# A change to a kernel

A Trainium2 kernel in raw Bass. Each change is traced through the code before it is run; then its result is given, and at the end why.

## The inputs

From the reference program:

~~~python
D_MODEL = 1024
BATCH = 1
SEQ = 2048
DEPTH = 1
DEC_BATCH = 8
DEC_SEQ = 8
PAST_LEN = 16384
PAGE_SIZE = 128
N_META = 16
HEAD_DIM = 64
ATT_HEADS = D_MODEL // HEAD_DIM
KV_HEADS = ATT_HEADS // 4
GQA_GROUP = ATT_HEADS // KV_HEADS
ATT_WIDTH = ATT_HEADS * HEAD_DIM
KV_WIDTH = KV_HEADS * HEAD_DIM
WINDOW = 128
ATT_SCALE = HEAD_DIM ** -0.5
ML_HEADS = 4
ML_WIDTH = D_MODEL
ML_DHEAD = ML_WIDTH // ML_HEADS
CHUNK = 128
ROPE_THETA = 10000.0
RMS_EPS = 1e-6
IN_WIDTHS = (ATT_WIDTH, KV_WIDTH, KV_WIDTH, ATT_WIDTH, ML_WIDTH, ML_WIDTH, ML_WIDTH, ML_WIDTH, ML_WIDTH, ML_HEADS, ML_HEADS, D_MODEL, D_MODEL)
N_IN = sum(IN_WIDTHS)
F_GATE_OFF = sum(IN_WIDTHS[:10])
kernel_name = "hybrid_swa_sink_mlstm_gated_merge_step"
_drawn_inputs = setup_inputs
def setup_inputs(seed: int = 0) -> dict:
    key = jax.random.key(seed)
    ks = jax.random.split(key, 20)
    f32 = jnp.float32
    x_prompt = jax.random.normal(ks[0], (BATCH, SEQ, D_MODEL), f32)
    x_sample = jax.random.normal(ks[1], (DEC_BATCH, DEC_SEQ, D_MODEL), f32)
    cache_win_k = jax.random.normal(ks[2], (DEPTH, DEC_BATCH, WINDOW, KV_HEADS, HEAD_DIM), f32)
    cache_win_v = jax.random.normal(ks[3], (DEPTH, DEC_BATCH, WINDOW, KV_HEADS, HEAD_DIM), f32)
    cache_meta_k = jax.random.normal(ks[4], (DEPTH, DEC_BATCH, N_META, KV_HEADS, HEAD_DIM), f32)
    cache_meta_v = jax.random.normal(ks[5], (DEPTH, DEC_BATCH, N_META, KV_HEADS, HEAD_DIM), f32)
    state_C = 0.05 * jax.random.normal(ks[6], (DEPTH, DEC_BATCH, ML_HEADS, ML_DHEAD, ML_DHEAD), f32)
    state_n = 0.1 * jnp.abs(jax.random.normal(ks[7], (DEPTH, DEC_BATCH, ML_HEADS, ML_DHEAD), f32))
    state_m = jax.random.normal(ks[8], (DEPTH, DEC_BATCH, ML_HEADS), f32)
    meta_tokens = jax.random.normal(ks[9], (N_META, D_MODEL), f32)
    g_pre = 1.0 + 0.05 * jax.random.normal(ks[10], (DEPTH, D_MODEL), f32)
    w_in = jax.random.normal(ks[11], (DEPTH, D_MODEL, N_IN), f32) * (D_MODEL ** -0.5)
    b_in = 0.02 * jax.random.normal(ks[12], (DEPTH, N_IN), f32)
    b_in = b_in.at[:, F_GATE_OFF:F_GATE_OFF + ML_HEADS].add(jnp.linspace(3.0, 6.0, ML_HEADS, dtype=f32))
    sinks = 0.5 * jax.random.normal(ks[13], (DEPTH, ATT_HEADS), f32)
    w_pa = jax.random.normal(ks[14], (DEPTH, ATT_WIDTH, D_MODEL), f32) * (ATT_WIDTH ** -0.5)
    w_pb = jax.random.normal(ks[15], (DEPTH, ML_WIDTH, D_MODEL), f32) * (ML_WIDTH ** -0.5)
    w_out = jax.random.normal(ks[16], (DEPTH, D_MODEL, D_MODEL), f32) * (D_MODEL ** -0.5)
    g_post = 1.0 + 0.05 * jax.random.normal(ks[17], (DEPTH, D_MODEL), f32)
    return {"x_prompt": x_prompt, "x_sample": x_sample,
            "cache_win_k": cache_win_k, "cache_win_v": cache_win_v,
            "cache_meta_k": cache_meta_k, "cache_meta_v": cache_meta_v,
            "state_C": state_C, "state_n": state_n, "state_m": state_m,
            "meta_tokens": meta_tokens, "g_pre": g_pre, "w_in": w_in, "b_in": b_in, "sinks": sinks,
            "w_pa": w_pa, "w_pb": w_pb, "w_out": w_out, "g_post": g_post}
def setup_inputs(seed=0):
    import zlib
    import numpy as np
    out = dict(_drawn_inputs(seed))
    spreads = {}
    factors = {'sinks': 8.0}
    for name, (base, spread) in spreads.items():
        noise = np.random.default_rng([zlib.crc32(name.encode()), seed]).standard_normal(out[name].shape)
        drawn = base * np.exp(spread * noise) if base else spread * noise
        out[name] = __import__('jax').numpy.asarray(drawn.astype(out[name].dtype))
    for name, factor in factors.items():
        out[name] = (out[name] * factor).astype(out[name].dtype)
    return out
~~~

## The kernel

This version passes the check below. Parts that the changes do not touch are left out, as marked.

~~~python
from contextlib import ExitStack
import numpy as np
import concourse.bass as bass
from concourse import mybir
F32 = mybir.dt.float32
F32R = mybir.dt.float32r
ACT = mybir.ActivationFunctionType
ALU = mybir.AluOpType
AX_X = mybir.AxisListType.X
P = 128
D = 1024
KT = D // P
# ... lines 13 to 20 left out
KVH = 4
# ... lines 22 to 26 left out
MD = 256
# ... lines 28 to 42 left out
C_IF = C_ZM + D
C_GA = C_IF + 2 * MH
C_GB = C_GA + D
# ... lines 46 to 150 left out
    slot = staged(k, c)
# ... lines 152 to 180 left out
def prelude(nc, k):
    with ExitStack() as ctx:
# ... lines 183 to 186 left out
        def sem(name):
            return k.sem(name)
# ... lines 189 to 366 left out
        def _(dve):
# ... lines 368 to 433 left out
            link(V.memset(k.vaug[:, :, MD:MD + 1], 1.0))
# ... lines 435 to 527 left out
def mlstm(nc, k):
    A, B, C = 0, 2 * MD, 4 * MD
    with ExitStack() as ctx:
# ... lines 531 to 534 left out
        def sem(name):
            return k.sem(name)
# ... lines 537 to 540 left out
        to = sb("ml_to", [P, MD])
# ... lines 542 to 549 left out
        wqk = sb("ml_wqk", [P, P])
# ... lines 551 to 561 left out
        p_s, p_n, p_u = pb("ml_ps"), pb("ml_pn"), [pb("ml_pu0"), pb("ml_pu1")]
        proj_a, proj_b, proj_c = sem("proj_a"), sem("proj_b"), sem("proj_c")
        qk_ready, vo_ready, z_ready = sem("qk_ready"), sem("vo_ready"), sem("z_ready")
# ... lines 565 to 569 left out
        kw_ready, n_done, u_done, um_done = sem("kw_ready"), sem("n_done"), sem("u_done"), sem("um_done")
# ... lines 571 to 591 left out
        def prepared(n):
            unit, part = (n - 1) // 3, (n - 1) % 3
            if n < 1 or unit >= N_PASS * KH:
                return ()
            return range(N_PAIR * unit + 2 * part, N_PAIR * unit + (2, 4, 7)[part])
        def split_plan(h, t, part):
# ... lines 598 to 601 left out
            return [((proj_a, proj_b, proj_c)[c // 4], NT * (h + 1), k.ML[h] + 10 + c)
                    for c in plan.get((t, part), ()) if c < chunks]
        def load_bias(eng, h):
            for i, c in enumerate((C_QM, C_KM, C_VM, C_OM, C_ZM)):
                eng.dma_start(bias[:, h % 2, i * MD:(i + 1) * MD],
                              k.b_in[0:1, c + h * MD:c + (h + 1) * MD].to_broadcast([P, MD])).then_inc(bias_in[h % 2], 16)
        @block.sync
        def _(sp):
            load_bias(sp, 0)
# ... lines 611 to 621 left out
            def store_prep(c):
                unit = c // N_PAIR
                sp.wait_ge(prep_lo, c + 1)
                sp.dma_start(k.w_split[unit // KH, PREP[c % N_PAIR], :, :, unit % KH, :],
                             prep_split[:, c % 2].bitcast(F32)).then_inc(prep_out[c % 2], 16)
            load_prep(0)
            def slot(h, t, n, u, half):
                if isinstance(t, int) and t == 0:
                    if h + 1 < MH:
                        if h >= 1:
                            sp.wait_ge(z_ready, NT * h)
                        load_bias(sp, h + 1)
# ... lines 634 to 637 left out
                for c in prepared(n - 1):
                    store_prep(c)
                    if c % N_PAIR == N_PAIR - 1 and c + 1 < N_PAIR * N_PASS * KH:
                        load_prep(c // N_PAIR + 1)
# ... lines 642 to 681 left out
            for s in prep_out:
                sp.wait_ge(s, 16 * N_PAIR * N_PASS * KH // 2)
        @block.scalar
        def _(act):
# ... lines 686 to 724 left out
            def splits(h, t, part):
                for block_free, count, c in split_plan(h, t, part):
# ... lines 727 to 734 left out
        def _(pool):
# ... lines 736 to 749 left out
            def prepare(c):
                G = nc.gpsimd
                unit, i = c // N_PAIR, c % N_PAIR
# ... lines 753 to 758 left out
                elif slot == T3:
# ... lines 760 to 764 left out
                elif slot == T4:
# ... lines 766 to 776 left out
        def _(dve):
# ... lines 778 to 780 left out
            def evict_a(h, n):
                dve.wait_ge(bias_in[h % 2], 80 * (h // 2 + 1))
                dve.wait_ge(proj_a, n + 1)
# ... lines 784 to 787 left out
            def evict_b(h, n, u):
                dve.wait_ge(proj_b, n + 1)
# ... lines 790 to 792 left out
                V.tensor_tensor(k.vaug[:, u, 0:MD], p_b[:, 0:MD], bias[:, h % 2, B:B + MD], ALU.add)
                V.tensor_tensor(o[:, u], p_b[:, MD:2 * MD], bias[:, h % 2, B + MD:C], ALU.add).then_inc(vo_ready, 1)
            def evict_c(h, n, u):
                dve.wait_ge(proj_c, n + 1)
                V.tensor_tensor(z[:, u], p_c[:, 0:MD], bias[:, h % 2, C:C + MD], ALU.add).then_inc(z_ready, 1)
            evict_a(0, 0)
            evict_b(0, 0, 0)
            evict_c(0, 0, 0)
            def slot(h, t, n, u, half):
                tile0 = isinstance(t, int) and t == 0
                last = isinstance(t, int) and t == NPT
                more = not (last and h == MH - 1)
                hn = h + 1 if last else h
                tc = bass.ds(t, 1)
                if more:
                    evict_a(hn, n + 1)
# ... lines 809 to 811 left out
                if not is_first(n, 1):
                    dve.wait_ge(n_done, n)
                    dve.wait_ge(wexp_ready, n)
                V.tensor_tensor(qat[:, :, :], qkt[:, 0:JD, :], rows[:, u, 1, :].unsqueeze(1).to_broadcast([P, JD, P]),
                                ALU.mult).then_inc(qat_ready, 1)
                V.scalar_tensor_tensor(out=wlog[:, :], in0=rows[:, u, 0, :], scalar=k.g_col[:, h, tc],
                                       in1=k.lmask[:, 0 if tile0 else 1, :], op0=ALU.add,
                                       op1=ALU.min).then_inc(wlog_ready, 1)
                if tile0:
                    dve.wait_ge(qat_ready, n + 1)
                    dve.wait_ge(qz_clear, 1)
                    V.tensor_copy(own_rows, qat[:, :, S0:P].rearrange("p j (b t) -> p b j t", t=DT)).then_inc(qz_ready, 1)
                    if h:
                        dve.wait_ge(nout_ready, 2 * (h - 1) + 1)
                    V.tensor_copy(cs[:, :, :, MD], n0_head(h)).then_inc(ncol_ready, 1)
                if more:
                    evict_b(hn, n + 1, 1 - u)
                dve.wait_ge(tanh_ready, n + 1)
                V.scalar_tensor_tensor(out=zo[:, :], in0=to[:, :], scalar=1.0, in1=z[:, u], op0=ALU.add,
                                       op1=ALU.mult).then_inc(zo_ready, 1)
                dve.wait_ge(s_done, n + 1)
                dve.wait_ge(wexp_ready, n + 1)
                V.scalar_tensor_tensor(out=wqk[:, :], in0=p_s[:, 2 * P:3 * P], scalar=MD ** -0.5, in1=wexp[:, :],
                                       op0=ALU.mult, op1=ALU.mult).then_inc(wqk_ready, 1)
                dve.wait_ge(zo_ready, n + 1)
# ... lines 837 to 844 stand in the diff
                    dve.wait_ge(um_done, h + 1)
# ... lines 846 to 851 stand in the diff
                dve.wait_ge(den_step, 3 * n + 1)
                V.tensor_tensor(den[:, 1:2], p_n[:, MD:MD + 1], den[:, 0:1], ALU.max).then_inc(den_step, 1)
                dve.wait_ge(den_step, 3 * n + 2)
                V.reciprocal(den[:, 2:3], den[:, 1:2]).then_inc(den_step, 1)
                dve.wait_ge(den_step, 3 * n + 3)
                dve.wait_ge(gate_ready, n + 1)
                if not is_first(n, 1):
                    dve.wait_ge(y_tr, n)
                V.scalar_tensor_tensor(out=y[:, :], in0=p_n[:, 0:MD], scalar=den[:, 2:3], in1=gate[:, :],
                                       op0=ALU.mult, op1=ALU.mult).then_inc(y_ready, 1)
                if tile0:
                    for b in range(NB):
                        c = NB * h + b
                        for j in range(JD):
                            dve.wait_ge(us_done if j else us_half, c + 1)
                            V.scalar_tensor_tensor(out=cs[:, b, j, :], in0=cs[:, b, j, :],
                                                   scalar=k.al_smp[:, b, h:h + 1], in1=p_u[j][:, 0:MD + 1],
                                                   op0=ALU.mult, op1=ALU.add).then_inc(cs_ready if j else cs_half, 1)
                    dve.wait_ge(cs_half, NB * (h + 1))
                    dve.wait_ge(cs_ready, NB * (h + 1))
                    V.tensor_copy(nout_head(h), cs[:, :, :, MD]).then_inc(nout_ready, 1)
# ... lines 873 to 888 left out
            def splits(h, t, part):
                for block_free, count, c in split_plan(h, t, part):
# ... lines 891 to 896 left out
        def _(pe):
# ... lines 898 to 910 left out
            def block_a(h, n, u, new, between=None):
                proj_ab(h, n, u, p_a, A, 2 * MD, proj_a, qk_ready, 4 if new else None, between)
            def block_b(h, n, u, new, between=None):
                proj_ab(h, n, u, p_b, B, 2 * MD, proj_b, vo_ready, 8 if new else None, between)
# ... lines 915 to 925 left out
            def slot(h, t, n, u, half):
                tile0 = isinstance(t, int) and t == 0
                last = isinstance(t, int) and t == NPT
                more = not (last and h == MH - 1)
                hn = h + 1 if last else h
                if more:
                    block_a(hn, n + 1, 1 - u, last, (lambda j: state_updates(h, j)) if t == 1 else None)
                if t == 1:
                    pe.sem_inc(u_done, 1)
                if not is_first(n, 1):
                    y_transposed(n - 1)
                    pe.wait_ge(qkt_ready, n)
                pe.wait_ge(qk_ready, n + 1)
                for j in range(2 * JD):
                    q = T.transpose(p_t[:, j * P:(j + 1) * P], qk[:, j * P:(j + 1) * P], k.ident[:, :])
                q.then_inc(qk_tr, 1)
                if more:
                    block_b(hn, n + 1, 1 - u, last, (lambda j: sample_rows(h, n, j - 3)) if tile0 else None)
                pe.wait_ge(qkt_ready, n + 1)
                if not is_first(n, 1):
                    pe.wait_ge(wqk_ready, n)
# ... lines 947 to 952 stand in the diff
                    block_c(hn, n + 1, 1 - u, last, (lambda j: sample_rows(h, n, 5 + j) if j < 3 else None) if tile0 else None)
                pe.wait_ge(wqk_ready, n + 1)
                pe.wait_ge(vo_ready, n + 1)
                if not is_first(n, 1):
                    pe.wait_ge(y_ready, n)
                if tile0:
                    mixed_tile(h, n, u)
                    return
                pe.wait_ge(qat_ready, n + 1)
                pe.wait_ge(c_ready, n)
                for j in range(JD):
                    T.matmul(p_n[:, 0:MD + 1], qat[:, j, :], cn[:, h % 2, j, :], start=(j == 0), stop=False)
                T.matmul(p_n[:, 0:MD + 1], wqk[:, :], k.vaug[:, u, :], start=False, stop=True).then_inc(n_done, 1)
                pe.wait_ge(kw_ready, n + 1)
                pe.wait_ge(cs_ready, NB * (h + 1))
                for j in range(JD):
                    q = T.matmul(p_u[j][:, 0:MD + 1], kw[:, j * P:(j + 1) * P], k.vaug[:, u, :], start=True, stop=True)
                q.then_inc(u_done, 1)
            def sample_rows(h, n, b):
                if not 0 <= b < NB:
                    return
                if b == 0:
                    pe.wait_ge(qz_ready, h + 1)
                    pe.wait_ge(ncol_ready, h + 1)
                    pe.wait_ge(cs_in, 16 * NB * (h + 1))
                    if h:
                        pe.wait_ge(y_ready, n)
# ... lines 980 to 988 stand in the diff
                for j in range(JD):
# ... lines 990 to 995 stand in the diff
                pe.wait_ge(kwz_ready, c + 1)
                for j in range(JD):
                    if b == 0:
                        pe.wait_ge(c_ready, n + 1)
                    else:
                        pe.wait_ge(cs_ready if j else cs_half, c)
                    T.matmul(p_u[j][:, 0:MD + 1], kwz[S0:P, b, j * P:(j + 1) * P], k.vaug[S0:P, n % 2, :],
                             start=True, stop=True).then_inc(us_done if j else us_half, 1)
            all_steps(MH, slot)
            pe.wait_ge(y_ready, last_n + 1)
            pe.wait_ge(yt_ready, last_n)
            for j in range(JD):
                q = T.transpose(p_c[:, MD + j * P:MD + (j + 1) * P], y[:, j * P:(j + 1) * P], k.ident[:, :])
            q.then_inc(y_tr, 1)
            pe.wait_ge(qkt_ready, last_n + 1)
            pe.wait_ge(nout_ready, 2 * MH)
            for j in range(JD):
                q = T.transpose(p_t[0:NB * MH + MH, j * P:(j + 1) * P], nout[:, j, :], k.ident[:, :])
            q.then_inc(n_tr, 1)
def attention(nc, k):
# ... lines 1016 to 1019 left out
    with ExitStack() as ctx:
# ... lines 1021 to 1024 left out
        def sem(name):
            return k.sem("at_" + name)
# ... lines 1027 to 1081 left out
        proj_a, proj_b = sem("proj_a"), sem("proj_b")
# ... lines 1083 to 1093 left out
        waited, early_in = sem("waited"), sem("early_in")
# ... lines 1095 to 1097 left out
        last_m = KVH * NT - 1
# ... lines 1099 to 1104 left out
        def _(sp):
            def load_bias(a):
                for c, width, at in ((C_QA, W, QC), (C_KA, HD, KC), (C_VA, HD, VC), (C_ZA, W, ZC)):
                    src = k.b_in[0:1, c + a * width:c + (a + 1) * width]
                    sp.dma_start(bias[:, a % 2, at:at + width], src.to_broadcast([P, width])).then_inc(bias_in, 16)
            load_bias(0)
# ... lines 1111 to 1124 left out
            sp.dma_start(perm[:, :, :, :], k.c_perm).then_inc(cache_in, 16)
            def y_dram(a, t):
                if isinstance(t, int):
                    return k.y_t[t, :, JD * a:JD * (a + 1), :]
                return k.y_t[bass.ds(t, 1), :, JD * a:JD * (a + 1), :].rearrange("o p j n -> (o p) j n")
            def slot(a, t, m, u, half):
                nxt = isinstance(t, int) and t >= NPT - 1
                load_h(sp, k, BASE + m + 2, u, t - (NPT - 1) + (a + 1) // KVH if nxt else t + 2, True)
                if isinstance(t, int) and t == 0 and a + 1 < KVH:
                    sp.wait_ge(z_ready, m + 1)
                    sp.wait_ge(qkv_ready, m + 1)
                    load_bias(a + 1)
                if isinstance(t, int) and t == 0 and a + 1 < KVH:
                    for c in range(STG):
                        load_chunk(sp, k, k.AT[a] + 5 + c)
                if not is_first(m, 1):
                    prev = (a - 1, NPT) if isinstance(t, int) and t == 0 else (a, t - 1)
                    sp.wait_ge(yt_ready, m)
                    sp.dma_start(y_dram(*prev), yt[:, 1 - u]).then_inc(y_out[1 - u], 16)
                if isinstance(t, int) and t == 0 and a + 1 == KVH:
                    sp.wait_ge(k.w_lo_ready, len(k.chunks))
# ... lines 1146 to 1152 stand in the diff
                    sp.wait_ge(kvo_ready, 4 * a + 2)
                    for j, (om, osm) in enumerate(((k.o_p_mk, k.o_s_wk), (k.o_p_mv, k.o_s_wv))):
                        sp.dma_start(om[0, 0, :, a], kvo[0:NMETA, j]).then_inc(kv_out, 16)
                        for b in range(NB):
                            sp.dma_start(osm[0, b, WIN - DT:, a], kvo[S0 + DT * b:S0 + DT * (b + 1), j]).then_inc(kv_out, 16)
                    if a + 1 < KVH:
                        load_chunk(sp, k, k.AT[a] + 5 + STG)
                if isinstance(t, int) and t == NPT:
                    sp.wait_ge(kvo_ready, 4 * a + 4)
                    for j, o in enumerate((k.o_p_wk, k.o_p_wv)):
                        sp.dma_start(o[0, 0, :, a], kvo[:, j]).then_inc(kv_out, 16)
# ... lines 1164 to 1175 stand in the diff
        def _(pool):
            nc.gpsimd.memset(vs[:, :, :], 0.0).then_inc(setup, 1)
            nc.gpsimd.memset(kt[:, :], 0.0).then_inc(setup, 1)
            nc.gpsimd.memset(smm[:, :, :], 0.0).then_inc(setup, 1)
            pool.wait_ge(setup, 3)
            def keep_v(a, t, m, u):
                pool.wait_ge(qkv_ready, m + 1)
                if not is_first(m, 1):
                    pool.wait_ge(o_done, m)
                if isinstance(m, int) and m % NT == 0 and m:
                    pool.wait_ge(kvo_ready, 4 * a)
                v = qkv[:, VC:ZC]
                nc.gpsimd.tensor_tensor(vs[:, key_slot(a, u), :], v, k.ones[:, 0:HD], ALU.mult).then_inc(v_ready, 1)
            keep_v(0, 0, 0, 0)
            def slot(a, t, m, u, half):
                last = isinstance(t, int) and t == NPT
                tile0 = isinstance(t, int) and t == 0
                if not (is_last(t) and a == KVH - 1):
                    pool_split_h(nc, k, BASE + m + 2, u, (proj_a, m + 1))
                if tile0 or last:
# ... lines 1196 to 1206 left out
        def _(act):
            def slot(a, t, m, u, half):
                tile0 = isinstance(t, int) and t == 0
# ... lines 1210 to 1214 left out
                if not (is_last(t) and a == KVH - 1):
                    act_split_h(nc, k, BASE + m + 2, u, 16 * ((BASE // 2) + half + 2), (proj_a, m + 1))
# ... lines 1217 to 1220 left out
                if not tile0:
# ... lines 1222 to 1241 left out
                if tile0:
                    samples(a)
                    splits(a, t)
            def splits(a, t):
                if isinstance(t, int) and t in (0, NPT - 1) and a + 1 < KVH:
                    if t == 0:
                        act.wait_ge(proj_a, NT * a + 1)
# ... lines 1249 to 1269 left out
            act.wait_ge(y_tr, last_m + 1)
            act.wait_ge(y_out[last_m % 2], 16 * (last_m // 2))
            nc.scalar.activation(yt[:, last_m % 2], p_b[:, W:2 * W].rearrange("p (j c) -> p j c", c=P),
                                 ACT.Copy, scale=0.5).then_inc(yt_ready, 1)
        @block.vector
        def _(dve):
            V = nc.vector
            def evict_a(a, m):
                dve.wait_ge(proj_a, m + 1)
# ... lines 1279 to 1309 left out
            def evict_z(a, m, u):
                dve.wait_ge(bias_in, 64 * (a + 1))
                dve.wait_ge(proj_b, m + 1)
# ... lines 1313 to 1325 left out
            def slot(a, t, m, u, half):
                tile0 = isinstance(t, int) and t == 0
                last = isinstance(t, int) and t == NPT
                more = not (last and a == KVH - 1)
# ... lines 1330 to 1336 left out
                if tile0:
                    V.tensor_copy(kt[:, 0:NMETA], p_t[:, 2 * P:2 * P + NMETA])
                V.tensor_copy(kt[:, NMETA + ks * P:NMETA + (ks + 1) * P], p_t[:, 2 * P:3 * P]).then_inc(kt_ready, 1)
                if not tile0:
                    splits(a, t)
                if tile0:
# ... lines 1343 to 1360 left out
                if tile0:
# ... lines 1362 to 1366 left out
                if more:
# ... lines 1368 to 1375 left out
                if tile0:
# ... lines 1377 to 1388 left out
                if more:
# ... lines 1390 to 1397 left out
                if tile0:
# ... lines 1399 to 1438 left out
        def _(pe):
# ... lines 1440 to 1446 left out
            def block_b(a, m, u, new):
# ... lines 1448 to 1451 left out
                project(nc, p_b[:, 0:W], k.h_hi[:, u], k.h_lo[:, u], k, attn_base(a) + ZC, W).then_inc(proj_b, 1)
            def block_a(a, m, u):
                ready(a, m, u, qkv_ready)
                project(nc, p_a[:, 0:ZC], k.h_hi[:, u], k.h_lo[:, u], k, attn_base(a), ZC).then_inc(proj_a, 1)
# ... lines 1456 to 1463 left out
            def slot(a, t, m, u, half):
                tile0 = isinstance(t, int) and t == 0
                last = isinstance(t, int) and t == NPT
                more = not (last and a == KVH - 1)
                an = a + 1 if last else a
                pe.wait_ge(rot_ready, 2 * m + 2)
                if not is_first(m, 1):
                    pe.wait_ge(kt_ready, m)
                    pe.wait_ge(pt_ready, (GRP + 1) * m)
                    pe.wait_ge(smp_dve, DVE_N * (a if tile0 else a + 1))
# ... lines 1474 to 1477 left out
                if more:
# ... lines 1479 to 1487 left out
                if tile0:
# ... lines 1489 to 1491 left out
                if more:
                    block_a(an, m + 1, 1 - u)
                if not is_first(m, 1):
                    pe.wait_ge(y_ready, m)
                    if more:
# ... lines 1497 to 1501 left out
                if tile0:
# ... lines 1503 to 1509 left out
                for g in range(GRP):
                    pe.wait_ge(pt_ready, (GRP + 1) * m + g + 1)
                    o = p_o[:, g * HD:(g + 1) * HD]
                    T.matmul(o, pt[:, g, 0:P], vs[:, 0, :], start=(g == 0), stop=False,
                             skip_group_check=True)
                    T.matmul(o, pt[:, g, P:2 * P], vs[:, 1, :], start=False, stop=False, skip_group_check=True)
                pe.wait_ge(pt_ready, (GRP + 1) * (m + 1))
                last_o = T.matmul(p_o[:, 0:W], ptm[:, :], vm[:, a % 2, :], start=False, stop=True, skip_group_check=True)
                last_o.then_inc(o_done, 1)
                if tile0:
                    samples(a, m, u)
            def samples(a, m, u):
# ... lines 1522 to 1549 left out
                for i in range(2):
# ... lines 1551 to 1553 left out
                    T.matmul(o[:, cols], spt[:, i, P:2 * P], vmeta[:, kc], start=True, stop=False, skip_group_check=True)
                    T.matmul(o[:, cols], spt[:, i, 2 * P:], vs[:, key_slot(a, m % 2), :], start=False, stop=False,
                             skip_group_check=True)
                    for b in range(4):
                        q = T.matmul(o[32 * b:32 * b + 32, cols], spt[:, i, 32 * b:32 * b + 32],
                                     vwin[:, 4 * i + b, kc], start=False, stop=(b == 3), skip_group_check=True)
# ... lines 1560 to 1562 left out
                    for i in range(2):
                        q = T.matmul(p_s[0][:, g * HD:(g + 1) * HD], perm[:, i, g, :], os[:, i, :], start=(i == 0),
                                     stop=(i == 1))
                q.then_inc(smp_pe, 1)
            run_steps(pe, KVH, slot)
            pe.wait_ge(y_ready, last_m + 1)
            pe.wait_ge(yt_ready, last_m)
            y_transposed(last_m)
LW = 512
KH = KT // 2
NA = 4
N_PASS = 5
GA, PA, GB, PB, OUT = range(N_PASS)
N_ITEM = 1 + NPT // 2
N_PAIR_ITEMS = N_ITEM - 1
N_SINGLE, N_PAIR = 4, 7
N_PROD = N_SINGLE + N_PAIR * N_PAIR_ITEMS
Q_ALL = N_PASS * N_PROD
G_ALL = N_PASS * N_ITEM
B11, T1, T2, B21, T3, B22, T4 = range(7)
PREP = (B11, T1, B21, T3, B22, T2, T4)
# ... lines 1584 to 1589 stand in the diff
RAW_OF = {B11: R11, T1: R11, T2: R11, B21: R21, T3: R12, B22: R22, T4: R21}
SINGLE_SLOT = (T3, B22, B11, B21)
P1, P5, P6, P2, P7, P3, P4 = range(7)
STORING = (GA, PA, GB, OUT)
SCALING = (PA, PB, OUT)
GATING = (GA, GB)
def place(q):
    s, j = q // N_PROD, q % N_PROD
    i = min(j // N_PAIR, N_PAIR_ITEMS)
    return s, i, j - N_PAIR * i
def first_product(g):
    return g // N_ITEM * N_PROD + N_PAIR * (g % N_ITEM)
def is_single(g):
    return g % N_ITEM == N_PAIR_ITEMS
def begins(q):
    if 0 <= q < Q_ALL:
        s, i, j = place(q)
        return N_ITEM * s + i if j == 0 else None
    return G_ALL if q == Q_ALL else None
def pairs_before(g):
    return g - g // N_ITEM
# ... lines 1611 to 1621 left out
def block_slots():
    at, spare = [list(range(N_PAIR))], [N_PAIR, N_PAIR + 1]
    for s in range(1, N_PASS):
        old = at[-1]
        at.append([old[FORMER[b]] if b in FORMER else spare[(B11, T1).index(b)] for b in range(N_PAIR)])
        spare = [old[B11], old[B21]]
    return at
SLOT_AT = block_slots()
# ... lines 1630 to 1632 left out
    if slot in SINGLE_SLOT:
# ... lines 1634 to 1636 left out
    if slot in FORMER:
        return last_use(s - 1, FORMER[slot])
    return last_use(s - 2, (B11, B21)[(B11, T1).index(slot)]) if s > 1 else None
def load_count(s, slot):
    at = SLOT_AT[s][slot]
    return (64 if at == 6 else 32) * sum(SLOT_AT[r].count(at) for r in range(1, s + 1))
def load_begins(s, slot, part):
    if slot in FORMER:
        return first_product(N_ITEM * s) + LOAD_AT[slot][part]
    return first_product(N_ITEM * (s - 1) + 2) + 2 * (slot == T1) + part
def load_block(eng, k, s, slot, part, w_rest, landed):
    at = SLOT_AT[s][slot]
    src, rows = k.w_split[s, slot, :, part], slice(KH * part, KH * (part + 1))
    if at == 6:
        for i in range(2):
            eng.dma_start(k.w_all[:, i, rows, 2 * LW:W_COLS].bitcast(F32),
                          src[:, :, i * (LW // 2):(i + 1) * (LW // 2)]).then_inc(landed, 16)
    elif 2 <= at < 6:
        eng.dma_start(k.w_all[:, at % 2, rows, (at // 2 - 1) * LW:(at // 2) * LW].bitcast(F32), src).then_inc(landed, 16)
    else:
        eng.dma_start((k.w_early[:, at, part] if at < 2 else w_rest[:, at - 7, part]).bitcast(F32), src).then_inc(landed, 16)
def tail(nc, k):
    with ExitStack() as ctx:
# ... lines 1660 to 1663 left out
        def sem(name):
            return k.sem("tl_" + name)
        w_rest = sb("w", [P, 2, 2, KH, LW], F32R)
        raw = [k.h_raw, sb("raw", [P, 2, KT, P])]
        sums = sb("sums", [P, 4, KH, P])
        t1 = sb("t1", [P, LW])
        u2 = sb("u2", [P, LW])
        p5 = sb("p5", [P, LW])
        p7 = sb("p7", [P, LW])
        c = sb("c", [P, 2, D])
        e = sb("e", [P, 4, D])
        bias = sb("bias", [P, D + LW])
        small = sb("small", [P, 8])
        eps, ss, sd, rstd = small[:, 0:1], small[:, 1:3], small[:, 3:5], small[:, 5:7]
        db = bias[:, D:]
        mt = bias[:, 0:D].rearrange("p (j n) -> p j n", n=P)
        gpost, junk = e[:, 2], e[:, 3]
        c_single = e[:, 2]
        bank_x, bank_y, bank_z = [pb("x0"), pb("x1")], [pb("y0"), pb("y1")], [pb("z0"), pb("z1")]
        bank_t = [pb("t0"), pb("t1")]
        w_in = [sem(f"w_in{i}") for i in range(N_SLOT)]
        raw_in = [sem("raw_in0"), sem("raw_in1")]
        sums_ready, a_hi, a_lo, prod = sem("sums_ready"), sem("a_hi"), sem("a_lo"), sem("prod")
# ... lines 1687 to 1692 stand in the diff
        tanh_ready = [sem("tanh0"), sem("tanh1")]
        merged = [sem("merged0"), sem("merged1")]
        mt_tr, mt_ready, mt_out = sem("mt_tr"), sem("mt_ready"), [sem("mt_out0"), sem("mt_out1")]
        bias_in, db_ready, gpost_in, eps_set = sem("bias_in"), sem("db_ready"), sem("gpost_in"), sem("eps_set")
        ss_ready, sd_ready, rstd_ready, normed = sem("ss_ready"), sem("sd_ready"), sem("rstd_ready"), sem("normed")
        block = ctx.enter_context(nc.Block())
        def raw_block(g, row, half):
            return raw[g % 2][:, row, half * KH:(half + 1) * KH, :]
        def raw_count(g):
            return 16 * (g // 2 + g % 2)
        def a_part(q, part):
            return k.a_all[:, part, RING[q % NA]]
        def w_row(at, part, t):
            if at < 2:
                return k.w_early[:, at, part, t, :]
            if at < 6:
                return k.w_all[:, at % 2, KH * part + t, (at // 2 - 1) * LW:(at // 2) * LW]
            if at == 6:
                return k.w_all[:, :, KH * part + t, 2 * LW:W_COLS]
            return w_rest[:, at - 7, part, t, :]
# ... lines 1713 to 1733 left out
            if row == 1 or g // N_ITEM <= PB:
                return g - 2 if is_single(g - 1) else g - 1
            return g - 1
        def c_free(eng, g, row):
            if is_single(g) and g // N_ITEM < PB:
                if g > N_ITEM:
                    wait_stored(eng, g - N_ITEM, row)
                return
            h = row_before(g, row)
            if h < 0:
                return
            if h // N_ITEM == OUT:
                eng.wait_ge(scaled[row], row_uses(SCALING, h, row))
            elif h // N_ITEM in STORING:
                wait_stored(eng, h, row)
            else:
                eng.wait_ge(mt_tr, row_order(h, row) + 1)
        @block.sync
        def _(sp):
            def load_weights(s, slot, part):
# ... lines 1754 to 1759 stand in the diff
                    for y_out in k.at_y_out:
                        sp.wait_ge(y_out, 16 * KVH * NT // 2)
                if s == OUT:
                    sp.wait_ge(mt_out[0], 16 * (row_order(g, n - 1) + 1))
                    sp.wait_ge(mt_out[1], 16 * (row_order(g, n - 1) + 1))
                src = (k.h_t[t:t + n], k.y_t[t:t + n, :, 0:KT], k.h_t[t:t + n], k.y_t[t:t + n, :, KT:2 * KT],
                       k.m_t[t:t + n])[s]
                sp.dma_start(raw[g % 2][:, 0:n], src.rearrange("a p j n -> p a j n")).then_inc(raw_in[g % 2], 16)
            def load_bias(col):
                sp.dma_start(bias[:, 0:D], k.b_in[0:1, col:col + D].to_broadcast([P, D])).then_inc(bias_in, 16)
            def load_e(g, row):
                s, t, n = g // N_ITEM, tile_rows(g)[row], row_uses(SCALING, g, row)
                if s == OUT and g % N_ITEM:
                    wait_stored(sp, g - 1, row)
                elif n > 1:
                    sp.wait_ge(scaled[row], n - 1)
                if s == OUT:
                    if t == 0:
                        sp.dma_start(e[S0:P, 0], k.x_sample.rearrange("b t d -> (b t) d")).then_inc(e_in[0], 16)
                    else:
# ... lines 1780 to 1788 left out
                sp.dma_start(e[:, 2 + row], k.pa_t[tile_rows(g)[row]]).then_inc(e_in[2 + row], 16)
            def store(g, row):
                s, t = g // N_ITEM, tile_rows(g)[row]
                if s in GATING:
                    sp.wait_ge(tanh_ready[row], row_uses(GATING, g, row))
                    sp.dma_start((k.ga_t if s == GA else k.gb_t)[t], c_row(g, row)).then_inc(stored(g, row), 16)
                elif s == PB:
                    for j in range(2):
                        sp.wait_ge(mt_ready, 2 * row_order(g, row) + j + 1)
                        sp.dma_start(k.m_t[t, :, j * KH:(j + 1) * KH], mt[:, j * KH:(j + 1) * KH]).then_inc(mt_out[j], 16)
                else:
                    sp.wait_ge(scaled[row], row_uses(SCALING, g, row))
                    if s == PA:
                        sp.dma_start(k.pa_t[t], c_row(g, row)).then_inc(stored(g, row), 16)
                    elif t == 0:
                        sp.dma_start(k.o_y_s.rearrange("b t d -> (b t) d"), e[S0:P, row]).then_inc(c_out[row], 16)
                    else:
                        sp.dma_start(k.o_y_p[0, (t - 1) * P:t * P], e[:, row]).then_inc(c_out[row], 16)
            def begun(q):
                g = begins(q)
                return g if g is not None and 0 < g < G_ALL else None
# ... lines 1810 to 1817 stand in the diff
                        for part in range(2):
                            if q == load_begins(s, slot, part):
                                load_weights(s, slot, part)
                g = begun(q + 3)
                if g is not None and g + 1 < G_ALL:
                    sp.wait_ge(a_lo, split_count(first_product(g)))
                    load_raw(g + 1)
                if q == first_product(N_ITEM * PA + 1):
                    sp.wait_ge(c21_ready, N_PAIR_ITEMS)
                    sp.wait_ge(u2b_ready, N_PAIR_ITEMS)
                    sp.wait_ge(c11_ready, N_ITEM)
                    sp.wait_ge(c12_ready, N_ITEM)
                    load_bias(C_GB)
                if q == first_product(N_ITEM * OUT) + 2:
                    sp.wait_ge(merged[0], N_ITEM)
                    sp.dma_start(gpost, k.g_post.to_broadcast([P, D])).then_inc(gpost_in, 16)
                g = begun(q + 6)
                if g is not None and g // N_ITEM in (PA, PB) and g % N_ITEM == 0:
                    load_e(g, 0)
                g = begun(q)
                if g is not None and (g // N_ITEM in (PA, PB) and g % N_ITEM or g == N_ITEM * OUT):
# ... lines 1839 to 2158 left out
                    g = begins(q - 1 - 2 * row)
                    if g and row < len(tile_rows(g - 1)) and (g - 1) // N_ITEM == OUT:
                        norm_row(g - 1, row)
        @block.tensor
        def _(pe):
            T = nc.tensor
            def transposes(g, row):
                pe.wait_ge(merged[row], row_uses((PB,), g, row))
                if row_order(g, row):
                    pe.wait_ge(mt_ready, 2 * row_order(g, row))
                for j in range(KT):
                    last = T.transpose(bank_t[j // KH][:, (j % KH) * P:(j % KH + 1) * P], c[:, row, j * P:(j + 1) * P],
                                       k.ident[:, :])
                last.then_inc(mt_tr, 1)
            def bank_of(bank, at):
                return bank[:, :].rearrange("p (c n) -> p c n", c=2) if at == 6 else bank[:, :]
            def product(q):
                s, i, j = place(q)
                g = N_ITEM * s + i
                par, m = g % 2, pairs_before(g)
                slot = SINGLE_SLOT[j] if is_single(g) else j
# ... lines 2180 to 2187 stand in the diff
                    bank, fresh = (bank_z if j < 2 else bank_x)[par], j in (0, 2)
                    if j == 0:
                        pe.wait_ge(c12_ready, g - 1)
                    if j == 2:
                        pe.wait_ge(c11_ready, g - 1)
                else:
                    bank = {P1: bank_x, P2: bank_x, P5: bank_z, P3: bank_z, P6: bank_y, P7: bank_y, P4: bank_y}[j][par]
                    fresh = j in (P1, P5, P6, P7)
                    if j == P1 and g > 1:
                        pe.wait_ge(c11_ready, g - 1)
                    elif j == P5 and g > 1:
                        pe.wait_ge(c12_ready, g - 1)
                    elif j == P6 and g > 0 and pairs_before(g - 1) > 0:
                        pe.wait_ge(c21_ready, pairs_before(g - 1))
                    elif j == P2:
                        pe.wait_ge(t1_ready, m + 1)
                    elif j == P7:
                        pe.wait_ge(u2_ready, m + 1)
                    elif j == P3:
                        pe.wait_ge(p5_ready, m + 1)
                    elif j == P4:
                        pe.wait_ge(p7_ready, m + 1)
                for t in range(KH):
                    hi, lo = a_part(q, 0)[:, t, :], a_part(q, 1)[:, t, :]
                    T.matmul(bank_of(bank, at), hi, w_row(at, 0, t), start=fresh and t == 0, stop=False,
                             skip_group_check=True)
                    T.matmul(bank_of(bank, at), hi, w_row(at, 1, t), start=False, stop=False, skip_group_check=True)
                    last = T.matmul(bank_of(bank, at), lo, w_row(at, 0, t), start=False, stop=t == KH - 1,
                                    skip_group_check=True)
# ... lines 2217 to 2219 left out
                for row in range(2):
                    g = begins(q - 1 - 2 * row)
                    if g and row < len(tile_rows(g - 1)) and (g - 1) // N_ITEM == PB:
                        transposes(g - 1, row)
def hybrid_layer(nc, k):
    with ExitStack() as ctx:
        def sb(name, shape, dt=F32):
            return ctx.enter_context(nc.sbuf_tensor(name, shape, dt))
        def sem(name):
            return ctx.enter_context(nc.semaphore(name))
        k.sem = sem
        k.chunks, k.ML, k.AT = all_chunks()
        k.landed, slot_total = [], [0] * (2 * STG)
        for c, (m, _, _) in enumerate(k.chunks):
            slot_total[stage_slot(k, c)] += 32 if m == "kv" else 16
            k.landed.append(slot_total[stage_slot(k, c)])
        k.h_t = nc.dram_tensor("h_t", [NT, P, KT, P], F32).ap()
        k.y_t = nc.dram_tensor("y_t", [NT, P, 2 * KT, P], F32).ap()
        k.rows_t = nc.dram_tensor("rows_t", [MH * NT, 2, P], F32).ap()
        k.ga_t = nc.dram_tensor("ga_t", [NT, P, D], F32).ap()
# ... lines 2240 to 2246 stand in the diff
        k.ident = sb("ident", [P, P])
        with nc.sbuf_tensor("stage", [P, STG, KT, P], F32) as k.stage, nc.sbuf_tensor("prep_raw", [P, 4, LW], F32) as k.prep_raw:
            pass
        k.w_early = sb("w_early", [P, 2, 2, KH, LW], F32R)
        k.w_all = sb("w_all", [P, 2, KT, W_COLS], F32R)
        k.w_hi, k.w_lo = k.w_all[:, 0], k.w_all[:, 1]
        k.h_raw = sb("h_raw", [P, 2, KT, P])
        k.a_all = sb("a_all", [P, 2, NA, KH, P], F32R)
        k.h_hi = k.a_all[:, 0].rearrange("p (u i) j n -> p u (i j) n", u=2)
        k.h_lo = k.a_all[:, 1].rearrange("p (u i) j n -> p u (i j) n", u=2)
        k.stage_landed = [sem(f"stage_landed{i}") for i in range(2 * STG)]
        k.w_hi_ready = sem("w_hi_ready")
        k.w_lo_ready = sem("w_lo_ready")
        k.h_in = [sem("h_in0"), sem("h_in1")]
        k.h_hi_ready = sem("h_hi_ready")
        k.h_lo_ready = sem("h_lo_ready")
        k.ones_set = sem("ones_set")
        mixers(nc, k)
        nc.clear_and_free_semaphores(k.mixer_sems)
        nc.all_engine_barrier()
        tail(nc, k)
def scan_and_mlstm(nc, k):
    with ExitStack() as ctx:
# ... lines 2270 to 2279 left out
        k.vaug = sb("vaug", [P, 2, MD + 1])
# ... lines 2281 to 2292 left out
    k.sem = mixer_sem
# ... lines 2294 to 2299 left out
    k.sem = stage_sem
_INS = ["x_prompt", "x_sample", "cache_win_k", "cache_win_v", "cache_meta_k", "cache_meta_v", "state_C", "state_n",
        "state_m", "meta_tokens", "g_pre", "w_in", "b_in", "sinks", "w_pa", "w_pb", "w_out", "g_post"]
_OUTS = [("y_p", (1, SEQ, D)), ("y_s", (NB, DT, D)), ("p_wk", (1, 1, WIN, KVH, HD)), ("p_wv", (1, 1, WIN, KVH, HD)),
         ("p_mk", (1, 1, NMETA, KVH, HD)), ("p_mv", (1, 1, NMETA, KVH, HD)), ("p_c", (1, 1, MH, MD, MD)),
         ("p_n", (1, 1, MH, MD)), ("p_m", (1, 1, MH)), ("s_wk", (1, NB, WIN, KVH, HD)), ("s_wv", (1, NB, WIN, KVH, HD)),
         ("s_c", (1, NB, MH, MD, MD)), ("s_n", (1, NB, MH, MD)), ("s_m", (1, NB, MH))]
class Shared:
    def __init__(self, ins, outs):
# ... lines 2309 to 2327 left out
        self.o_p_mv, self.o_p_c, self.o_p_n, self.o_p_m, self.o_s_wk = (
            outs["p_mv"], outs["p_c"], outs["p_n"], outs["p_m"], outs["s_wk"])
# ... lines 2330 to 2346 left out
~~~

## The check

Each version is built for the chip and then run in the instruction-level simulator with its race detector on. The run must end, and the outputs must be finite and agree with the reference within bounds. A version can fail by a data race, a semaphore race, a deadlock, NaN or inf, wrong values, a read of memory that it has not written, or a refusal by the build. The simulator fills memory that was never written with NaN and refuses most reads of bytes that still belong to an earlier tile. The race detector takes semaphore waits and drains, with what follows from them, as order. Queue order serves between TensorE's matmuls and transposes, except in the row-tile case below; on another engine it does not order a compute instruction's write after an earlier compute instruction's read, whatever the distance. It also counts as data races, when nothing orders them, two engines on one PSUM bank and 32-partition quadrant, reads included; two matmuls from different row tiles of one tiling mode into one bank and quadrant; and two Pool instructions in which different Q7 cores both read or both write the same 16 partitions, the cores being counted from each operand's start partition. A wait on an engine's compute instruction covers its earlier compute instructions. Most reads of SBUF or PSUM bytes last written under another tensor's name are refused, padding included.

## Change 1, to the kernel above

~~~diff
--- before.py
+++ after.py
@@ -837,8 +837,6 @@
                 V.scalar_tensor_tensor(out=gate[:, :], in0=tz[:, :], scalar=1.0, in1=zo[:, :], op0=ALU.add,
                                        op1=ALU.mult).then_inc(gate_ready, 1)
                 splits(h, t, "c")
-                if more:
-                    evict_c(hn, n + 1, 1 - u)
                 if tile0:
                     if h >= 2:
                         dve.wait_ge(c_out, 16 * (h - 1))
@@ -846,6 +844,8 @@
                     for j in range(JD):
                         q = V.tensor_copy(cn[:, h % 2, j, :], p_u[j][:, 0:MD + 1])
                     q.then_inc(c_ready, 1)
+                if more:
+                    evict_c(hn, n + 1, 1 - u)
                 dve.wait_ge(n_done, n + 1)
                 V.tensor_scalar(den[:, 0:1], p_n[:, MD:MD + 1], -1.0, k.em_col[:, h, tc], ALU.mult,
                                 ALU.max).then_inc(den_step, 1)
@@ -947,6 +947,8 @@
                 for j in range(JD):
                     q = T.matmul(p_s[:, 2 * P:3 * P], qkt[:, JD + j, :], qkt[:, j, :], start=(j == 0), stop=(j == JD - 1))
                 q.then_inc(s_done, 1)
+                if tile0:
+                    meta_state(h, n, u)
                 if more:
                     if not is_first(n, 1):
                         pe.wait_ge(yt_ready, n)
@@ -980,9 +982,8 @@
                 for j in range(JD):
                     T.matmul(p_n[S0:P, 0:MD + 1] if b or j else p_n[:, 0:MD + 1], qz_rows(b, j), cs[:, b, j, :], start=(b == 0 and j == 0), stop=False,
                              skip_group_check=True)
-            def mixed_tile(h, n, u):
-                T.matmul(p_n[:, 0:MD + 1], wqk[:, :], k.vaug[:, u, :], start=False, stop=True,
-                         skip_group_check=True).then_inc(n_done, 1)
+            def meta_state(h, n, u):
+                pe.wait_ge(vo_ready, n + 1)
                 pe.wait_ge(kw_ready, n + 1)
                 if h >= 1:
                     pe.wait_ge(c_ready, n)
@@ -990,6 +991,9 @@
                     q = T.matmul(p_u[j][:, 0:MD + 1], kw[0:NMETA, j * P:(j + 1) * P], k.vaug[0:NMETA, u, :],
                                  start=True, stop=True)
                 q.then_inc(um_done, 1)
+            def mixed_tile(h, n, u):
+                T.matmul(p_n[:, 0:MD + 1], wqk[:, :], k.vaug[:, u, :], start=False, stop=True,
+                         skip_group_check=True).then_inc(n_done, 1)
             def state_updates(h, b):
                 c, n = NB * h + b, NT * h
                 pe.wait_ge(n_done, n + 1)
@@ -1146,7 +1150,7 @@
                     sp.wait_ge(k.w_hi_ready, len(k.chunks))
                     sp.wait_ge(proj_a, m)
                     sp.wait_ge(proj_b, m)
-                    for slot in range(4):
+                    for slot in range(N_EARLY):
                         for part in range(2):
                             load_block(sp, k, 0, slot, part, None, early_in)
                 if isinstance(t, int) and t == 0:
@@ -1164,12 +1168,7 @@
             run_steps(sp, KVH, slot)
             sp.wait_ge(yt_ready, last_m + 1)
             sp.dma_start(y_dram(KVH - 1, NPT), yt[:, last_m % 2]).then_inc(y_out[last_m % 2], 16)
-            sp.wait_ge(proj_a, last_m + 1)
-            sp.wait_ge(proj_b, last_m + 1)
-            for slot in range(4, N_PAIR):
-                for part in range(2):
-                    load_block(sp, k, 0, slot, part, None, k.late_in)
-            sp.wait_ge(early_in, 32 * 4)
+            sp.wait_ge(early_in, 32 * N_EARLY)
             sp.wait_ge(k.h_lo_ready, (MH + KVH) * NT + 1)
             sp.wait_ge(k.h_in[1], 16 * ((MH + KVH) * NT // 2 + 1))
         @block.gpsimd
@@ -1584,6 +1583,7 @@
 FORMER = {T2: T1, B21: T2, T3: T4, B22: T3, T4: B22}
 LOAD_AT = {T2: (-9, -8), B21: (-6, -4), T3: (-3, -2), B22: (-1, 0), T4: (2, 3)}
 N_SLOT = 9
+N_EARLY = 4
 RING = (0, 2, 3, 1)
 SPLIT_BEFORE = (0, 3)
 R11, R12, R21, R22 = range(4)
@@ -1687,6 +1687,7 @@
         t1_ready, u2_ready, u2b_ready = sem("t1_ready"), sem("u2_ready"), sem("u2b_ready")
         p5_ready, p7_ready, s5_ready = sem("p5_ready"), sem("p7_ready"), sem("s5_ready")
         c11_ready, c12_ready, c21_ready, c22_ready = sem("c11"), sem("c12"), sem("c21"), sem("c22")
+        late_in = sem("late_in")
         c_out, single_out = [sem("c_out0"), sem("c_out1")], sem("single_out")
         e_in = [sem(f"e_in{i}") for i in range(4)]
         scaled = [sem("scaled0"), sem("scaled1")]
@@ -1754,6 +1755,9 @@
                 if freed_by(s, slot) is not None:
                     sp.wait_ge(prod, freed_by(s, slot))
                 load_block(sp, k, s, slot, part, w_rest, w_in[SLOT_AT[s][slot]])
+            def load_late(slot):
+                for part in range(2):
+                    load_block(sp, k, 0, slot, part, w_rest, late_in)
             def load_raw(g):
                 s, t, n = g // N_ITEM, tile_rows(g)[0], len(tile_rows(g))
                 if g == N_ITEM * PA:
@@ -1810,8 +1814,11 @@
             def ended(q, row):
                 g = begins(q)
                 return g - 1 if g and row < len(tile_rows(g - 1)) else None
+            load_bias(C_GA)
+            load_late(T3)
             load_raw(1)
-            load_bias(C_GA)
+            load_late(B22)
+            load_late(T4)
             for q in range(Q_ALL + 8):
                 for s in range(1, N_PASS):
                     for slot in range(N_PAIR):
@@ -2180,8 +2187,8 @@
                 at = SLOT_AT[s][slot]
                 if i == 0 and s:
                     pe.wait_ge(w_in[at], load_count(s, slot))
-                if q in range(4, N_PAIR):
-                    pe.wait_ge(k.late_in, (32, 64, 128)[q - 4])
+                if q in range(N_EARLY, N_PAIR):
+                    pe.wait_ge(late_in, (32, 64, 128)[q - N_EARLY])
                 if q not in SPLIT_BEFORE:
                     pe.wait_ge(a_lo, split_count(q + 1))
                 if is_single(g):
@@ -2240,7 +2247,6 @@
         k.gb_t = nc.dram_tensor("gb_t", [NT, P, D], F32).ap()
         k.pa_t = nc.dram_tensor("pa_t", [NT, P, D], F32).ap()
         k.m_t = nc.dram_tensor("m_t", [NT, P, KT, P], F32).ap()
-        k.late_in = sem("late_in")
         k.at_y_out, k.at_kv_out = [sem("at_y_out0"), sem("at_y_out1")], sem("at_kv_out")
         k.w_split = nc.dram_tensor("w_split", [N_PASS, N_PAIR, P, 2, KH, LW], F32).ap()
         k.weights = (k.w_in[:, C_GA:C_GA + D], k.w_pa, k.w_in[:, C_GB:C_GB + D], k.w_pb, k.w_out)
~~~

### Trace

1. The diff, hunk by hunk.
 - mlstm vector: `evict_c(hn, n + 1, 1 - u)` moves below the tile0 copy of `p_u` into `cn`.
 - mlstm tensor: tile0 now calls `meta_state` after `s_done` and before `block_c`. It is split from `mixed_tile` and gains `pe.wait_ge(vo_ready, n + 1)`.
 - attention sync: `range(4)` becomes `range(N_EARLY)`. The late loads of slots 4 to 6 go away with two waits on proj_a and proj_b, and the final wait becomes `32 * N_EARLY`.
 - Constants: `N_EARLY = 4`.
 - tail: new semaphore `late_in`, `load_late`, and loads of T3, B22 and T4 around `load_raw(1)` and `load_bias(C_GA)`. `product` waits on the new `late_in`.
 - hybrid_layer: `k.late_in` is removed.

2. Does meta_state deadlock at tile0 of head 0 (n=0, u=0)? PE waits `vo_ready >= 1`, which evict_b(0,0,0) gives up front. It then waits `kw_ready >= 1`. The producer of kw is in left-out lines; kw is built from qk and a weight column. Before the change PE waited for kw_ready only after block_c(1), wqk_ready(1) and n_done(1). A cycle needs kw(n) to depend on something PE issues after meta_state: block_c(n+1), n_done(n+1), or sample rows 5 to 7. The queue up to kw is partly hidden. In the printed DVE lines before the cn copy, the waits include tanh_ready, s_done, wexp_ready and zo_ready for n+1. The s_done increment precedes meta_state on PE.

3. Vector order at tile0: evict_a(n+1) needs proj_a, evict_b(n+1) needs proj_b, and both PE blocks precede meta_state. The wqk step needs s_done(n+1), also earlier. Gate needs tz from evict_c of tile n, which belongs to the previous slot. `splits(h, t, "c")` takes chunks with no visible proj_c wait beyond split_plan, whose targets are `NT * (h + 1)`. For proj_c chunks that target is head h's last projection, index NT*(h+1)-1, completed before the last slot ends. It is n+1 for the next slot, so it does not need block_c of this slot except at the head's end, and meta_state runs only at tile0.

4. Then the vector engine waits `um_done >= h + 1` before the cn copy. In the old order evict_c came before it, so PE could be in block_c while the vector engine waited proj_c. In the new order PE issues meta_state before block_c, so um_done comes without proj_c(n+1). evict_c then waits proj_c(n+2 counting from one), issued after meta_state. The two moves match and no cycle appears. Block_c itself waits yt_ready(n) and, inside its hidden helper, z_ready(n+1) for the previous tile. That eviction was in the previous slot, or the prologue, so it holds.

5. `c_ready` at h>=1: meta_state waits `c_ready >= n`. At h=1, n=17, c_ready must be 17. Increments are one per slot: tile0 gives one here, later slots are hidden but PE's `c_ready, n` at tile t shows one each. Slot n-1=16, the last of head 0, must have produced its copy. PE issued its u_done matmuls at the end of slot 16, and the vector engine's copy, if any, either ended slot 16 or stands in hidden lines at the start of slot 17. The old order made the same wait after block_c. If the copy sat after evict_c in the vector's slot 17, the old code would still reach um_done with it ahead. In slot 17 tile0 the vector's um_done wait blocks, so anything satisfying c_ready(n) stands before it. The only operation it could have depended on in old order was evict_c, now moved below. The hidden lines 809 to 811 and 873 to 888 come before or in the preceding slot, and the vector need not pass evict_c.

6. Does p_u hold a race? sample_rows use p_n, not p_u; state_updates write p_u in slot t=1, b=0 waiting `c_ready >= n + 1`. Meta_state overwrites p_u after c_ready(n), so the previous copy has been read. At head h>=1 the previous p_u users are the cs updates (state_updates of head h-1), before slot t=1's `pe.wait_ge(cs_ready, NB * (h + 1))`. At h=0, nothing earlier used p_u. Fine.

7. PSUM accumulation on p_n: sample_rows put the first `start` in p_n at b=0 and leave it open; meta_state now falls between rows b<=4 and b=5..7, with its own `start=True` in banks ml_pu0 and ml_pu1. The Trainium skill's PSUM page confines the clear to the bank written, so p_n bits stay. K=16 rows at partitions 0 to 15 versus sample rows with `S0:P`: they are different row tiles but in different banks, so the row-tile collision does not arise. P_u writes 128 partitions on both sides.

8. Reads in meta_state: `k.vaug[0:NMETA, u, :]` columns 0:MD come from evict_b(n), whose tensor_tensor precedes the one that increments vo_ready. A wait on an engine's compute instruction covers its earlier compute instructions, so vo_ready(n+1) closes it; the ones column is set in the prelude. The next writer of vaug[u] is evict_b(n+2) in the next vector slot. It follows n_done(n+1), and `n_done` comes after meta_state on PE. The kw rewrite is hidden; formerly its guard had to cover the meta matmuls issued after n_done, through um_done or c_ready; now the meta matmuls are earlier, so that guard holds at least as well.

9. cn writes: `V.tensor_copy(cn[:, h % 2...])` with c_out guard unchanged. evict_c writes z[1-u]. A former reader of z[1-u] was zo of slot n-1, same engine, but queue order does not order a write after an earlier read. zo_ready(n+1) is waited earlier in this slot, closing it. Sync's load_bias waits z_ready NT*h; it counts evict_c and is unaffected by a later position in the slot.

10. Does the moved evict_c create a PSUM conflict on p_c? y_transposed writes p_c's upper part, guarded by yt_ready. Block_c waits yt_ready(n) before writing. PE's next y_transposed(n) writes p_c columns MD onward in slot n+1, while the vector reads p_c[:, 0:MD] in evict_c(n+1). Is the transpose ordered after that read? PE in slot n+1 needs y_ready(n+1) for y_transposed(n), a vector instruction after evict_c in the queue, before and after the move; y_ready comes after `dve.wait_ge(n_done...)` and still follows evict_c. A wait on it covers that read.

11. Sample row waits: after meta_state, block_c's lambda runs sample_rows(h,n,5..7), then mixed_tile with n_done. State_updates wait n_done and kwz_ready. Their producer kwz is hidden; Pool or vector may wait um_done, which only comes earlier.

12. Attention sync: early_in totals 4 slots x 2 parts x 16 = 128 = 32*4, agreeing. Removed waits on proj_a and proj_b protected late slots writing into `k.w_all`; the tail starts after `nc.all_engine_barrier()`, and PE's last matmuls reading w_all precede it. A barrier with drains orders them. The last PE transpose of y_tr is waited by ACT too.

13. Which places do T3, B22 and T4 take at s=0? `SLOT_AT[0] = list(range(7))`, so slots 4, 5, 6. Slot 4: `2 <= at < 6`, w_all[:, 0, rows, 512:1024]; slot 5 w_all[:, 1, same]; slot 6 two DMAs per part. Counts: T3 32, B22 64, T4 adds 64 for 128. Product q=4..6 waits (32, 64, 128). q=4 is slot j=4=T3, q=5 B22, q=6 T4. Good if several DMAs share one semaphore: a wait at 32 can be met by increments of later loads. The DMA page of the Trainium skill warns of exactly this: intermediate values do not say which bytes landed.

14. Is that wait raceable here? Formerly all late loads on k.late_in were issued before the tail in attention's end, and q=4 waited 32 on it with the same hazard, so the passing code had the same partial waits; however, what ordered it? Attention's end had no late_in wait, so the old loads were in flight across the barrier likewise, with waits 32, 64, 128. The check passed those.

15. That alone is not a closure, so the queue is examined: all eight transfers are on SP, increment the same semaphore by 16, and the waits sit at whole multiples. The new code has load_raw(1), an other-semaphore DMA, between them. Whatever rule accepted 32 then, cumulative increments from one queue, sees the same sequence now: T3 two, B22 two, T4 four.

16. Semaphore lifetime: `k.late_in` was allocated in hybrid_layer outside mixer_sems; the new one is in `tail` through k.sem. Tail's `sem` returns `k.sem("tl_" + name)`; k.sem after mixers is stage_sem, by the printed `k.sem = stage_sem`, with w_in already made this way. Freed and cleared semaphore numbers are reused after clear and barrier. One more in the tail, one fewer outside.

17. New `w_rest` argument is unused for at<7. `load_late` defined before use; T3, B22, T4 are globals. In sync tail, `load_block` addresses k.w_split[0,...], stored in mlstm, with prep_out waited there. w_early overlap with raw: load_raw(1) writes `raw[1]`, a tail tensor. load_bias moves above load_raw(1).

18. Name hazard: attention's slot function uses `slot` as a loop name as before. Any remaining k.late_in reader in left-out lines would be an attribute error; the printed ones are replaced.

19. The forecast: no certain fault. The riskiest new access is meta_state's p_u write between the open p_n rows, closed by `c_ready, n` and by its separate banks; next comes the hidden kw producer, which could have needed a later PE step. The version is expected to pass.

Verdict before the run: it passes the check (chance of passing: 79 in 100).

### Result

The version failed with a semaphore race.

~~~text
SemaphoreRace: PE (I-23747) waits for semaphore $143 tl_late_in >= 32, which can be met by SP (I-18966) (incremented it to 16), SP (I-18967) (incremented it to 32) and also by SP (I-18973) (incremented it to 112), SP (I-18974) (incremented it to 128): on hardware the wait may pass after either.
~~~

## Trying a fix

Step 13 found it. tl_late_in >= 32 on PE guards T3, whose SP transfers I-18966 and I-18967 reach 32; T4's I-18973 and I-18974, reaching 112 and 128, may supply those increments instead. One semaphore per block makes every wait count all its increments, and keeps T3 from waiting on T4.

~~~diff
--- before.py
+++ after.py
@@ -1688,5 +1688,5 @@
         p5_ready, p7_ready, s5_ready = sem("p5_ready"), sem("p7_ready"), sem("s5_ready")
         c11_ready, c12_ready, c21_ready, c22_ready = sem("c11"), sem("c12"), sem("c21"), sem("c22")
-        late_in = sem("late_in")
+        late_in = [sem(f"late_in{i}") for i in range(N_PAIR - N_EARLY)]
         c_out, single_out = [sem("c_out0"), sem("c_out1")], sem("single_out")
         e_in = [sem(f"e_in{i}") for i in range(4)]
@@ -1758,5 +1758,5 @@
             def load_late(slot):
                 for part in range(2):
-                    load_block(sp, k, 0, slot, part, w_rest, late_in)
+                    load_block(sp, k, 0, slot, part, w_rest, late_in[slot - N_EARLY])
             def load_raw(g):
                 s, t, n = g // N_ITEM, tile_rows(g)[0], len(tile_rows(g))
@@ -2189,5 +2189,5 @@
                     pe.wait_ge(w_in[at], load_count(s, slot))
                 if q in range(N_EARLY, N_PAIR):
-                    pe.wait_ge(late_in, (32, 64, 128)[q - N_EARLY])
+                    pe.wait_ge(late_in[q - N_EARLY], (32, 32, 64)[q - N_EARLY])
                 if q not in SPLIT_BEFORE:
                     pe.wait_ge(a_lo, split_count(q + 1))
~~~

T3, B22 and T4 sit at indices 0, 1 and 2. Their totals are 32, 32 and 64, exactly what PE waits for, so no uncounted increment exists on any of the three semaphores. Two more semaphores are allocated, which likely fits. The load order is kept. A second fault could still show in the moved mlstm work, whose guards are partly in left-out lines, but its printed waits appear sound. Chance of passing: 86 in 100.

The patched version passed the check.

The run confirms that with a separate semaphore per block the race is gone, and that the moved mlstm hunks pass beside it; no run tested those hunks alone, and the patched version was not run on a chip. The patch cures the fault: each wait now counts the full total of its own block. It adds no order between the blocks and gives up no part of the change, at the price of two more semaphores.

## Why change 1 failed

The rule is in the Trainium skill's DMA page: completion is not FIFO per issuing engine, and a later DMA's early increments can fill an earlier one's count. Before the change `load_bias(C_GA)` followed these loads on SP's queue and PE had its completion, through `bias_in` and `t1_ready`, before this wait, which likely is why the old waits passed; now `load_bias(C_GA)` comes before the loads. A chip could be harmed too: `product(4)` could read `w_all` before T3 had fully landed (not run).

The trace in hindsight. Steps 14 and 15 went wrong. Step 13 was right: it reached the hazard and cited the warning. Step 14 then leaned on the fact that "The check passed those". Step 15 claimed that the checker "sees the same sequence now".

The sequence of increments is the same, but its place is not. The removed lines stood in attention's SP block, ahead of `load_bias(C_GA)` in SP's queue; the new ones stand in the tail, after it. The trace never asked what moving `load_bias(C_GA)` ahead of these loads would change.

"Cumulative increments from one queue" is no protection, since one queue does not order DMA completions. The printed code was enough: 32 and 64 are intermediate values of a total of 128, with all eight DMAs free to be in flight at once.

The forecast of a pass at 79 therefore set aside the warning that the trace had found. Two of the trace's side remarks are also false, without bearing on this failure. In step 6, the last users of `p_u` before `meta_state` at h >= 1 are the matmuls of the previous head's last tile and their readers, not the `cs` updates. In step 7, the `S0:P` in `sample_rows` names output partitions, while `cs[:, b, j, :]` is read on all partitions, so it names no row tile.

To carry over. When DMA loads or the DMAs behind them in their queue move, recheck every wait on the loads' semaphore: a wait for less than the total of the DMAs that can be in flight on it does not prove that the intended ones landed. Matching counts with the old code settle nothing once the order of the DMAs in the queue has changed.
